# A change to a kernel

A Trainium2 kernel in Tile. Each change is traced through the code before it is run; then its result is given, and at the end why.

## The inputs

From the reference program:

~~~python
D_MODEL = 1024
BATCH = 1
SEQ = 256
DEPTH = 2
N_MIXERS = 2
N_META = 16
D_FF = 2816
CONV_WIDTH = 3
HEAD_DIM = 64
V_DIM = 2 * HEAD_DIM
N_HEADS = D_MODEL // (2 * HEAD_DIM)
ROT_DIM = HEAD_DIM // 4
ROPE_THETA = 500000.0
Q_BLOCK = 128
FRONT_PAD = Q_BLOCK - N_META
N_CONV_LAYERS = (DEPTH + N_MIXERS - 1) // N_MIXERS
N_ATTN_LAYERS = DEPTH // N_MIXERS
NORM_EPS = 1e-6
SUBLN_EPS = 1e-5
NEG_INF = -1e30
HGRN_HEADS = 4
HGRN_KEY = 128
HGRN_VAL = 128
HGRN_KW = HGRN_HEADS * HGRN_KEY
HGRN_VW = HGRN_HEADS * HGRN_VAL
HGRN_CHUNK = 64
POOL_WINDOWS = (2, 4, 8, 16)
POOL_GROUP = 128
POOL_WIDTH = POOL_GROUP * len(POOL_WINDOWS)
FOX_HEADS = 16
FOX_HEAD_DIM = 64
FOX_WIDTH = FOX_HEADS * FOX_HEAD_DIM
FOX_BLOCK = 128
EVEN_IN = 2 * HGRN_KW + 2 * HGRN_VW + 2 * POOL_WIDTH
EVEN_MIX = HGRN_VW + POOL_WIDTH
ODD_IN = 4 * FOX_WIDTH + FOX_HEADS
N_EVEN = (DEPTH + 1) // 2
N_ODD = DEPTH // 2
EPS = 1e-6
_drawn_inputs = setup_inputs
def setup_inputs(seed=0):
    out = dict(first_inputs(seed))
    for name, value in second_inputs(seed + 1).items():
        if name != "x":
            out[name + "_2"] = value
    return out
def setup_inputs(seed=0):
    import zlib
    import numpy as np
    out = dict(_drawn_inputs(seed))
    spreads = {}
    factors = {'attn_subln_g': 4.893,
     'ln_ffn2': 3.231,
     'norm_g_2': 5.641,
     'ada_b_2': 5.787,
     'hgrn_lb_2': 8.0,
     'hgrn_onorm_g_2': 8.0,
     'pool_scale_2': 8.0,
     'fox_b_f_2': 4.202,
     'fox_qnorm_g_2': 8.0,
     'fox_knorm_g_2': 8.0}
    for name, (base, spread) in spreads.items():
        noise = np.random.default_rng([zlib.crc32(name.encode()), seed]).standard_normal(out[name].shape)
        drawn = base * np.exp(spread * noise) if base else spread * noise
        out[name] = __import__('jax').numpy.asarray(drawn.astype(out[name].dtype))
    for name, factor in factors.items():
        out[name] = (out[name] * factor).astype(out[name].dtype)
    return out
~~~

## The kernel

This version passes the check below. Parts that the changes do not touch are left out, as marked.

~~~python
import math
from collections import deque
from contextlib import ExitStack
import numpy as np
import concourse.bass as bass
import concourse.tile as tile
from concourse import mybir
F32 = mybir.dt.float32
F32R = mybir.dt.float32r
BF16 = mybir.dt.bfloat16
U32 = mybir.dt.uint32
AF = mybir.ActivationFunctionType
BARS = True
WB, WA, WS = 2, 7, 12
ARS = AF.Abs_reciprocal_sqrt
ALU = mybir.AluOpType
AX = mybir.AxisListType
P = 128
D = 1024
KT = D // P
NMETA = 16
T = 272
TX = 256
DFF = 2816
FT = DFF // P
SUB = 16
UNIT = 8
NCHUNK = 201
NUNIT = 401
NH = 6
NL = 5
LAMBDA_INIT = 0.8 - 0.6 * math.exp(-0.3)
LEVELS = (1, 2, 4, 8, 16, 32, 64)
WINDOWS = (2, 4, 8, 16)
class Cols:
    def __init__(self):
        self.at, self.n = {}, 0
    def add(self, name, n):
        self.at[name] = (self.n, self.n + n)
        self.n += n
CV = Cols()
# ... lines 42 to 61 left out
CT = Cols()
# ... lines 63 to 70 left out
    def put(name, v):
        c, o = (CT, t) if name in CT.at else (CT2, t2)
        a, b = c.at[name]
        o[: v.shape[0], a:b] = v.reshape(v.shape[0], -1)
# ... lines 75 to 104 left out
class Weights:
    def __init__(self, nc, pool, src):
        self.nc, self.pool, self.src = nc, pool, src
        self.plan = []
        self.raw, self.h, self.l = {}, {}, {}
        self.c = self.hn = self.ln = 0
    def load(self, parts=(SUB,), between=None):
        t = self.pool.tile([P, SUB * P], F32, tag="raw", name=f"raw{self.c}", bufs=3)
        a = 0
        for n in parts:
            b = a + n * P
            self.nc.sync.dma_start(out=t[:, a:b], in_=self.src[self.c, :, a:b])
            a = b
            if between and (f := between.pop(0)):
                f()
        self.raw[self.c] = t
        self.c += 1
    def chunk(self, c):
        while self.c <= min(c + 1, NCHUNK - 1):
            self.load()
        return self.raw[c]
    def part(self, u):
        w = UNIT * P
        return self.chunk(u // 2)[:, (u % 2) * w : (u % 2 + 1) * w]
    def split(self, uh, ul):
        while self.hn <= min(uh, NUNIT - 1):
            u, self.hn = self.hn, self.hn + 1
            r = self.part(u)
            self.h[u] = self.pool.tile([P, UNIT * P], F32R, tag="wh", name=f"wh{u}", bufs=NH)
            self.nc.scalar.copy(self.h[u], r)
        while self.ln <= min(ul, NUNIT - 1):
            u, self.ln = self.ln, self.ln + 1
            r = self.part(u)
            self.l[u] = self.pool.tile([P, UNIT * P], F32R, tag="wl", name=f"wl{u}", bufs=NL)
            self.nc.vector.tensor_tensor(out=self.l[u], in0=r, in1=self.h[u].bitcast(F32), op=ALU.subtract)
    def ahead(self):
        u = (len(self.plan) - 1) // UNIT
        self.split(u + NH - 1, u + NL - 1)
    def half(self, a):
        if a == 0:
            self.h[0] = self.pool.tile([P, UNIT * P], F32R, tag="wh", name="wh0", bufs=NH)
            self.l[0] = self.pool.tile([P, UNIT * P], F32R, tag="wl", name="wl0", bufs=NL)
            self.hn = self.ln = 1
        s = slice(a * UNIT * P // 2, (a + 1) * UNIT * P // 2)
        r = self.part(0)[:, s]
        self.nc.scalar.copy(self.h[0][:, s], r)
        self.nc.vector.tensor_tensor(out=self.l[0][:, s], in0=r, in1=self.h[0][:, s].bitcast(F32), op=ALU.subtract)
    def take(self, key):
        i = len(self.plan)
        self.plan.append(key)
        u, s = divmod(i, UNIT)
        if s == 0 and u > 0:
            self.split(u + NH - 2, u + NL - 2)
        return self.h[u][:, s * P : (s + 1) * P], self.l[u][:, s * P : (s + 1) * P]
def build(tc, nc, ap, stop=99):
    V, A, G, PE, S = nc.vector, nc.scalar, nc.gpsimd, nc.tensor, nc.sync
    mult, add, sub = ALU.mult, ALU.add, ALU.subtract
    def stt(out, a, s, b, op0, op1, **k):
        V.scalar_tensor_tensor(out=out, in0=a, scalar=s, in1=b, op0=op0, op1=op1, **k)
    def tt(e, out, a, b, op):
        e.tensor_tensor(out=out, in0=a, in1=b, op=op)
    def ts(e, out, a, s1, op0, s2=None, op1=None):
        if op1 is None:
            e.tensor_scalar(out=out, in0=a, scalar1=s1, scalar2=None, op0=op0)
        else:
            e.tensor_scalar(out=out, in0=a, scalar1=s1, scalar2=s2, op0=op0, op1=op1)
    sets = {AF.Silu: "silu_and_others", AF.Sigmoid: "sigmoid_and_others", AF.Exp: "natural_log_exp_and_others", AF.Ln: "natural_log_exp_and_others", ARS: "abs_reciprocal_sqrt_and_small"}
    loaded = [None]
    def table(f):
        if f in sets and loaded[0] != sets[f]:
            loaded[0] = sets[f]
            A.preload_act_table_set(sets[f])
    def act(out, a, f, **k):
        table(f)
        A.activation(out=out, in_=a, func=f, **k)
    glob = tc.tile_pool(name="glob", bufs=1)
    psp = tc.tile_pool(name="psum", bufs=4, space=bass.MemoryType.PSUM)
    with glob as gp, psp as ps, tc.tile_pool(name="tmp", bufs=2) as tp, tc.manual_schedule():
        def acc(tag="acc"):
            return ps.tile([P, 512], F32, tag=tag, name=tag)
        block1 = ExitStack()
        bp = block1.enter_context(tc.tile_pool(name="block1", bufs=1))
        def tmp(tag, n=T, dt=F32, bufs=2, pool=None):
            return (pool or tp).tile([P, n], dt, tag=tag, name=tag, bufs=bufs)
        cv = gp.tile([P, CV.n], F32, name="cv")
        ct = gp.tile([P, CT.n], F32, name="ct")
        H = gp.tile([P, KT, T], F32, name="H")
        xh = gp.tile([P, KT, T], F32R, name="xh")
        xl = gp.tile([P, KT, T], F32R, name="xl")
        fs = bp.tile([P, KT, T], F32, name="fs")
        W = Weights(nc, gp, ap["wst"])
# ... lines 196 to 199 left out
        hk(0, 1)
        W.load((4, 4, 8), between=[None, lambda: hk(1, 4)])
        hk(4, KT)
        W.load()
        S.dma_start(out=ct, in_=ap["ctab"])
        S.dma_start(out=cv[:, lam0:], in_=ap["cvec"][:, lam0:])
        def cvc(name, j=0, n=1):
            a = CV.at[name][0] + j
            return cv[:, a : a + n]
        def ctc(name, a=0, n=None):
            lo, hi = CT.at[name]
            return ct[:, lo + a : (hi if n is None else lo + a + n)]
        ones, ident = ctc("ones"), ctc("ident")
        sm = gp.tile([P, 16], F32, name="sm")
        V.memset(sm[:, 0:1], 1e-6)
        V.memset(sm[:, 1:2], 1e-5)
        V.memset(sm[:, 2:3], D * 1e-6)
        eps6, eps5, epsD = (sm[:, i : i + 1] for i in range(3))
        half = gp.tile([P, 4 * KT], F32, name="half")
        for n, (i, w) in enumerate(((0, "ffn1"), (0, "ffn2"), (1, "ffn1"), (1, "ffn2"))):
            ts(V, half[:, n * KT : (n + 1) * KT], cvc(f"{w}{i}1", 0, KT), 0.5, mult)
        mod = gp.tile([P, 2, 24], F32, name="mod")
        idle = gp.tile([P, 512], BF16, name="idle")
        G.memset(idle, 0.0)
        def warm(n):
            if n:
                p = acc("m")
                for _ in range(n):
                    PE.matmul(p, idle[:, :P], idle, start=True, stop=True)
        def mm3(out, w, a, b, start, stop):
            PE.matmul(out, w[0], a, start=start, stop=False)
            PE.matmul(out, w[0], b, start=False, stop=False)
            PE.matmul(out, w[1], a, start=False, stop=stop)
        def ada(dp):
            cond = dp.tile([P, KT], F32, name="cond")
            act(cond, cvc("c", 0, KT), AF.Silu)
            w512 = 512
            steps = [(l, pc, k) for l in range(2) for pc in range(6) for k in range(KT)]
            raws = {}
            def load(i):
                if i < len(steps):
                    l, pc, k = steps[i]
                    t = dp.tile([P, w512], F32, tag="aw", name="aw", bufs=4)
                    S.dma_start(out=t, in_=ap["ada"][l, k * P : (k + 1) * P, pc * w512 : (pc + 1) * w512])
                    raws[i] = t
            load(0)
            load(1)
            for i, (l, pc, k) in enumerate(steps):
                load(i + 2)
                w = raws.pop(i)
                if k == 0:
                    am = dp.tile([P, w512], F32, tag="am", name="am", bufs=2)
                    ts(G, am, w, cond[:, 0:1], mult)
                else:
                    pr = dp.tile([P, w512], F32, tag="ap", name="apr", bufs=1)
                    ts(G, pr, w, cond[:, k : k + 1], mult)
                    tt(G, am, am, pr, add)
                if k == KT - 1:
                    yield
                    pm = acc("m")
                    for j in range(4):
                        PE.matmul(pm[:, j : j + 1], am[:, j * P : (j + 1) * P], ones[:, 0:1], start=True, stop=True)
                    tt(V, mod[:, l, pc * 4 : pc * 4 + 4], pm[:, 0:4], cvc(f"adab{l}", pc * 4, 4), add)
                yield
        def root(out, src, dim, epscol, direct):
            if direct:
                act(out, src, ARS, scale=1.0 / dim, bias=epscol)
            else:
                act(out, src, AF.Ln, scale=1.0 / dim, bias=epscol)
                act(out, out, AF.Exp, scale=-0.5)
        def rstd_stages(src, n, dim, eps, epscol, tag="r", newton=V, pool=None, direct=False):
            w = max(n, T)
            s, r0, v = (tmp(f"rs{i}", w, pool=pool, bufs=1 if pool else 2)[:, :n] for i in range(3))
            r = tmp(tag, w, pool=pool)[:, :n]
            root(r0, src, dim, epscol, direct)
            ts(V, s, src, 1.0 / dim, mult, eps, add)
            yield
            if newton is V:
                tt(V, v, r0, r0, mult)
                stt(v, v, -0.5, s, mult, mult)
                stt(r, v, 1.5, r0, add, mult)
            else:
                tt(G, v, r0, r0, mult)
                tt(G, v, v, s, mult)
                ts(G, v, v, -0.5, mult, 1.5, add)
                tt(G, r, v, r0, mult)
            return r
        def rstd(*a, **k):
            g = rstd_stages(*a, **k)
            while True:
                try:
                    next(g)
                except StopIteration as e:
                    return e.value
        class Stats:
            def __init__(self, n):
                self.n, self.k, self.last = n, 0, None
                self.sacc = tmp("sacc")[:, :n]
            def add(self, src, last=False):
                if self.k == 0:
                    act(self.sacc, src, AF.Square)
                else:
                    sq = tmp("sq", bufs=3)[:, : self.n]
                    act(sq, src, AF.Square)
                    if last:
                        self.last = sq
                    else:
                        tt(G, self.sacc, self.sacc, sq, add)
                self.k += 1
            def sums(self):
                pm = acc("m")[:, : self.n]
                PE.matmul(pm, ones, self.sacc, start=True, stop=self.last is None)
                if self.last is not None:
                    PE.matmul(pm, ones, self.last, start=False, stop=True)
                return pm
        def post_tile(st, p, k, tok, gpost):
            st.add(p, k == KT - 1)
            act(fs[:, k, tok], p, AF.Copy, scale=gpost[:, k : k + 1])
        def boundary(st, tok, gpre, last=False, prologue=False, dst=None):
            n = tok.stop - tok.start
            dst = dst or tok
            first = st is not None and not last
            if first:
                fg, hg, x0 = (tmp(t, bufs=1)[:, :n] for t in ("fg", "hg", "x0"))
                ts(G, fg, fs[:, 0, tok], gpre[:, 0:1], mult, -16.0, mult)
                ts(G, hg, H[:, 0, tok], gpre[:, 0:1], mult)
            if st is not None:
                warm(WB)
                src = st.sums()
                warm(WA)
                r0, v, r = (tmp(t)[:, :n] for t in ("rs1", "rs2", "r"))
                act(r0, src, ARS, scale=1.0, bias=epsD)
                if first:
                    tt(G, fg, fg, r0, mult)
                tt(V, v, r0, r0, mult)
                stt(v, src, D * 1e-6, v, add, mult)
                if first:
                    stt(fg, v, 3.0, fg, sub, mult)
                stt(r, v, 3.0, r0, sub, mult)
                if first:
                    tt(V, xh[:, 0, dst], fg, hg, add)
                    tt(G, x0, fg, hg, add)
            pre = Stats(n)
            def update(k):
                h = H[:, k, tok]
                if st is not None:
                    t = tmp("bt", bufs=3)[:, :n]
                    stt(t, fs[:, k, tok], -16.0, r, mult, mult)
                    tt(V, h, h, t, add)
                return h
            def low(k):
                if first and k == 0:
                    tt(G, xl[:, 0, dst], x0, xh[:, 0, dst].bitcast(F32), sub)
                else:
                    stt(xl[:, k, dst], H[:, k, tok], gpre[:, k : k + 1], xh[:, k, dst].bitcast(F32), mult, sub)
            for k in range(first, KT):
                h = update(k)
                if first and k == 1:
                    low(0)
                if not last:
                    act(xh[:, k, dst], h, AF.Copy, scale=gpre[:, k : k + 1])
                    if prologue and k < 2:
                        W.half(k)
                    elif prologue and k % 2 == 0:
                        W.split(k // 2, 0)
                    if k > first:
                        low(k - 1)
                    if prologue and k and k % 2 == 0:
                        W.split(0, k // 2)
                pre.add(h, last and k == KT - 1)
            if not last:
                low(KT - 1)
            if first:
                pre.add(update(0))
            if prologue:
                W.split(NH - 2, NL - 2)
            return pre
        def pre_rstd(pre, n, direct=False):
            return rstd(pre.sums(), n, D, 1e-6, eps6, tag="rpre", direct=direct)
        active = []
        def slot():
            for g in list(active):
                if next(g, 1) == 1:
                    active.remove(g)
        def dense(keys, rhs, n, tag="acc"):
            p = acc(tag)[:, :n]
            for k, key in enumerate(keys):
                a, b = rhs(k)
                mm3(p, W.take(key), a, b, k == 0, k == len(keys) - 1)
                if k == 3 and active:
                    slot()
            return p
        def dense_group(keysets, rhs, n, order=None, tags=("acc",) * 4):
            pl = [acc(tags[i])[:, :n] for i in range(len(keysets))]
            nk = len(keysets[0])
            order = order or list(range(nk))
            for i, k in enumerate(order):
                a, b = rhs(k)
                if i:
                    for p, keys in zip(pl, keysets):
                        mm3(p, W.take(keys[k]), a, b, False, i == nk - 1)
                else:
                    ws = [W.take(keys[k]) for keys in keysets]
                    for part in range(2):
                        for p, w in zip(pl, ws):
                            PE.matmul(p, w[part], a, start=part == 0, stop=False)
                    for p, w in zip(pl, ws):
                        PE.matmul(p, w[0], b, start=False, stop=False)
                if active:
                    slot()
            return pl
        def xrhs(tok):
            return lambda k: (xh[:, k, tok], xl[:, k, tok])
        def ready_rhs(oh, ol, ready):
            def rhs(k):
                while k not in ready:
                    slot()
                return oh[:, k], ol[:, k]
            return rhs
        side = deque()
        def side_step():
            if side:
                try:
                    next(side[0])
                except StopIteration:
                    side.popleft()
        def ffn(i, name, tok, pre, gpost):
            n = tok.stop - tok.start
            with tc.tile_pool(name="ffn", bufs=1) as fp:
                hh = fp.tile([P, FT, n], F32R, name="hh")
                hl = fp.tile([P, FT, n], F32R, name="hl")
                gu = lambda half, j: [(f"{name}_w_gu", i, k, half * FT + j) for k in range(KT)]
                x = xrhs(tok)
                state = {}
                def part1(j, pg, pu):
                    t1 = tmp("f1", pool=bp)[:, :n]
                    tt(V, t1, pg, r, mult)
                    s = tmp("f2", pool=bp)[:, :n]
                    act(s, t1, AF.Silu)
                    tt(G, s, s, r, mult)
                    state[j] = (s, pu)
                def part2(j):
                    s, pu = state.pop(j)
                    hid = tmp("f3", pool=bp)[:, :n]
                    tt(V, hid, s, pu, mult)
                    act(hh[:, j], hid, AF.Copy)
                    tt(V, hl[:, j], hid, hh[:, j].bitcast(F32), sub)
                first = dense_group([gu(0, 0), gu(1, 0), gu(0, 1), gu(1, 1)], x, n, tags=("acc", "m", "acc", "m"))
                for j in range(2, FT):
                    pg = dense(gu(0, j), x, n)
                    side_step()
                    if j == 2:
                        r = pre_rstd(pre, n, True)
                    pu = dense(gu(1, j), x, n, "m")
                    if j == 2:
                        part1(0, first[0], first[1])
                        part1(1, first[2], first[3])
                        part2(0)
                    part1(j, pg, pu)
                    part2(j - 1)
                table(ARS)
                part2(FT - 1)
                st = Stats(n)
                for m in range(KT):
                    p = dense([(f"{name}_w_down", i, k, m) for k in range(FT)], lambda k: (hh[:, k], hl[:, k]), n)
                    if m == KT - 1:
                        W.ahead()
                    post_tile(st, p, m, tok, gpost)
                    side_step()
                return st
        def out_proj(wname, rhs, n, finish, order=None, mid=None):
            keys = lambda m: [(wname, 0, k, m) for k in range(KT)]
            for m, p in enumerate(dense_group([keys(m) for m in range(4)], rhs, n, order)):
                finish(m, p)
            for m in range(4, KT):
                p = dense(keys(m), rhs, n)
                if m == KT - 2 and mid:
                    table(mid)
                if m == KT - 1:
                    W.ahead()
                finish(m, p)
        def conv(pre):
            tok = slice(0, T)
            with tc.tile_pool(name="conv", bufs=1) as cp:
                oh = cp.tile([P, KT, T], F32R, name="oh")
                ol = cp.tile([P, KT, T], F32R, name="ol")
                ub = [cp.tile([P, T + 2], F32, name=f"ub{j}") for j in range(2)]
# ... lines 487 to 511 left out
                def start(*a):
                    g = evac(*a)
                    next(g)
                    active.append(g)
                first = dense_group([keys(0, 0), keys(1, 0), keys(2, 0), keys(0, 1)], x, T)
                for j in range(1, KT):
                    pb = dense(keys(0, j), x, T) if j > 1 else first.pop()
                    slot()
                    if j == 1:
                        r = pre_rstd(pre, T, True)
                    pc = dense(keys(1, j), x, T, "m")
                    slot()
# ... lines 524 to 528 left out
                st = Stats(T)
                out_proj("conv_w_out", lambda k: (oh[:, k], ol[:, k]), T, lambda m, p: post_tile(st, p, m, tok, cvc("mix01", 0, KT)))
                return st
        def diff_attention(pre):
            full, tok = slice(0, T), slice(NMETA, T)
            chunks = ((0, 16), (16, 128), (144, 128))
            with tc.tile_pool(name="attn", bufs=1) as cp:
                oh = cp.tile([P, KT, TX], F32R, name="aoh")
                ol = cp.tile([P, KT, TX], F32R, name="aol")
                identb = cp.tile([P, P], BF16, name="identb")
                trib = cp.tile([P, P], BF16, name="trib")
                V.tensor_copy(identb, ident)
                V.tensor_copy(trib, ctc("tri"))
                C = cp.tile([P, T], F32, name="ropec")
                Sn = cp.tile([P, T], F32, name="ropes")
                lam = cp.tile([P, 4], F32, name="lam")
                lt = cp.tile([P, 64], F32, name="lamt")
                for e in range(2):
                    tt(V, lt, cvc("lam", e * 128, 64), cvc("lam", e * 128 + 64, 64), mult)
                    V.tensor_reduce(out=lam[:, e : e + 1], in_=lt, axis=AX.X, op=add)
                act(lam[:, 0:2], lam[:, 0:2], AF.Exp)
                tt(V, lam[:, 2:3], lam[:, 1:2], lam[:, 0:1], sub)
                ts(V, lam[:, 2:3], lam[:, 2:3], -LAMBDA_INIT, add)
                nlam = lam[:, 2:3]
                sg = cp.tile([P, 1], F32, name="sg")
                ts(V, sg, cvc("subg"), 1.0 - LAMBDA_INIT, mult)
                swap = [i + 8 if i < 8 else i - 8 if i < 16 else i for i in range(32)]
                def raw(p, n, tag):
                    t = cp.tile([P, n], F32, tag=tag + "0", name=tag + "0", bufs=2)
                    act(t, p, AF.Copy)
                    return t
                def rope(t, tk, n, tag, e=G):
                    sh = tmp("sh", pool=cp)[:, :n]
                    V.stream_shuffle(out=sh, in_=t, mask=swap)
                    out = cp.tile([P, n], F32, tag=tag + "2", name=tag + "2", bufs=2)
                    tt(e, out, t, C[:, tk], mult)
                    tt(e, sh, sh, Sn[:, tk], mult)
                    tt(e, out, out, sh, add)
                    return out
                vts = {}
                def values(h, v):
# ... lines 570 to 577 left out
                    vt = cp.tile([P, 3 * P], F32, tag="vt", name="vt", bufs=2)
# ... lines 579 to 583 left out
                def key(h, k0):
                    yield
                    ks[h] = rope(k0, full, T, "k")
                def head(h, q0):
# ... lines 588 to 594 left out
                    ex0 = cp.tile([P, 2, 144], F32, tag="ex0", name="ex0", bufs=2)
                    ex1 = cp.tile([P, 2, T], F32, tag="ex1", name="ex1", bufs=2)
                    st4 = cp.tile([P, 12], F32, tag="st4", name="st4", bufs=2)
# ... lines 598 to 630 left out
                    at = cp.tile([P, 3 * P], F32, tag="at", name="at", bufs=3)
                    am = cp.tile([16, 2 * P], F32, tag="atm", name="atm", bufs=3)
# ... lines 633 to 642 left out
                    sq = cp.tile([P, TX], F32, tag="osq", name="osq", bufs=1)
                    act(sq, po, AF.Square)
                    o = cp.tile([P, TX], F32, tag="o", name="o", bufs=2)
# ... lines 646 to 665 left out
                def value(h, p):
                    v = cp.tile([P, T], F32, tag="v", name="v", bufs=2)
                    tt(V, v, p, r, mult)
                    active.append(values(h, v))
# ... lines 670 to 705 left out
        A2 = gp.tile([P, 2, KT], F32, name="A2")
        sh2 = gp.tile([P, KT, 2], F32, name="sh2")
        def modulation(l):
            stt(A2[:, l], mod[:, l, KT : 2 * KT], 1.0, cvc(f"ng{l}", 0, KT), add, mult)
            V.tensor_copy(sh2, mod[:, l, :KT].unsqueeze(2).to_broadcast([P, KT, 2]))
            act(xh[:, :, 0:2], sh2, AF.Copy)
            tt(V, xl[:, :, 0:2], sh2, xh[:, :, 0:2].bitcast(F32), sub)
        def scaled(p, r):
            cc = tmp("cc", 1, bufs=6)
            V.tensor_copy(cc, p[:, 0:1])
            t = tmp("ev", TX, bufs=3)
            tt(V, t, p[:, cols2], r, mult)
            return t, cc
        def evac(p, r, use):
            t, cc = scaled(p, r)
            def later():
                yield
                use(t, cc)
            g = later()
            next(g)
            active.append(g)
        def even_mixer(pre):
            with tc.tile_pool(name="even", bufs=1) as cp:
                inner = ExitStack()
                hp = inner.enter_context(tc.tile_pool(name="hgrn", bufs=1))
                new = lambda name, *shape, dt=F32, **k: cp.tile([P, *shape], dt, name=name, **k)
                newh = lambda name, *shape, dt=F32, **k: hp.tile([P, *shape], dt, name=name, **k)
                lev = newh("lev", len(LEVELS), P)
                cnt = new("cnt", 4, TX)
                pw = new("pw", 4, P)
                a, b = CT2.at["lev"]
                S.dma_start(out=lev, in_=ap["ctab2"][:, a:b])
                a, b = CT2.at["cnt"]
                S.dma_start(out=cnt, in_=ap["ctab2"][:, a:b])
                S.dma_start(out=pw, in_=ap["poolw"])
                oh, ol = new("eoh", KT, TX, dt=F32R), new("eol", KT, TX, dt=F32R)
                ready = set()
                sga, sgb = new("sga", 4, TX), new("sgb", 4, TX)
                kk, cum, q = newh("kk", 4, TX), newh("cum", 4, TX), newh("hq", 4, TX)
                vt = new("hvt", 4, 2, P)
                pm = new("hpm", 4, 2, P)
                pc = new("hpc", 4, P)
                pads = [new(f"pad{i}", 16 + TX) for i in range(4)]
                for t in pads:
                    G.memset(t[:, :16], 0.0)
                pads = [pads[:3], [pads[3]] + pads[1:3]]
                reset = newh("reset", 4 * TX, tag="hx", bufs=4)
                G.memset(reset, 1.0)
                G.memset(reset.rearrange("p (c t) -> p c t", t=64)[:, :, 0:1], 0.0)
                lbt = new("lbt", 6, 4)
                rows = [cvc(f"lb{i}", 0, 4) for i in range(3)]
                tt(V, lbt[:, 0], rows[0], rows[1], ALU.max)
                tt(V, lbt[:, 0], lbt[:, 0], rows[2], ALU.max)
                for i in range(3):
                    tt(V, lbt[:, 1 + i], rows[i], lbt[:, 0], sub)
                act(lbt[:, 1:4], lbt[:, 1:4], AF.Exp)
                tt(V, lbt[:, 4], lbt[:, 1], lbt[:, 2], add)
                tt(V, lbt[:, 4], lbt[:, 4], lbt[:, 3], add)
                V.reciprocal(out=lbt[:, 4], in_=lbt[:, 4])
                tt(V, lbt[:, 4], lbt[:, 4], lbt[:, 1], mult)
                ts(V, lbt[:, 5], lbt[:, 4], -1.0, mult, 1.0, add)
                lb, oml = lbt[:, 4], lbt[:, 5]
                keys = lambda j: [("even_w_in_2", 0, k, j) for k in range(KT)]
                flat = lambda t: t.rearrange("p h t -> p (h t)")
                done = {"q": 0, "levels": 0, "v": 0, "norms": 0}
                silu, raw = set(), []
                def split_o(k, o):
                    act(oh[:, k], o, AF.Copy)
                    yield
                    tt(V, ol[:, k], o, oh[:, k].bitcast(F32), sub)
                    ready.add(k)
                def pooled(j, pads, e):
                    yield
                    w, a = 1, 0
                    while w < WINDOWS[j]:
                        b = 1 if a != 1 else 2
                        tt(e, pads[b][:, 16:], pads[a][:, 16:], pads[a][:, 16 - w : 16 - w + TX], add)
                        a, w = b, 2 * w
                    t = new("pl", TX, tag="pl", bufs=3)
                    tt(e, t, pads[a][:, 16:], cnt[:, j], mult)
                    tt(e, t, t, pads[0][:, 16:], sub)
                    for _ in range(4):
                        yield
# ... lines 789 to 798 left out
                def gates():
# ... lines 800 to 821 left out
                    hp2 = inner.enter_context(tc.tile_pool(name="hgrn_out", bufs=1))
# ... lines 823 to 826 left out
                def sides(e, x, m, side, src):
                    v4 = lambda t: t.rearrange("p h (b two m) -> p (h b) two m", two=2, m=m)
                    tt(e, v4(x)[:, :, side], v4(x)[:, :, side], v4(src)[:, :, side], mult)
# ... lines 830 to 874 left out
                def scores(hh, a, b):
                    p = acc("m")
                    for i in range(4):
                        h, s = 2 * hh + i // 2, slice(i % 2 * P, (i % 2 + 1) * P)
                        PE.matmul(p[:, i * P : (i + 1) * P], a[:, h, s], b[:, h, s], start=True, stop=True)
                    return pm[:, 2 * hh : 2 * hh + 2].rearrange("p h c t -> p (h c) t"), p.rearrange("p (i t) -> p i t", t=P)
                def diagonal():
                    while done["q"] < 4:
                        yield
                    for hh in range(2):
                        out, pv = scores(hh, kk, q)
                        tt(V, out, pv, ident.unsqueeze(1).to_broadcast([P, 4, P]), mult)
                def values(h, it):
                    yield
                    pt = acc("m")
                    for c in range(2):
                        PE.transpose(pt[:, c * P : (c + 1) * P], it[:, c * P : (c + 1) * P], ident)
                    act(vt[:, h].rearrange("p c t -> p (c t)"), pt[:, :TX], AF.Copy)
                    done["v"] += 1
                def gating():
                    while raw:
                        part, h = raw.pop(0)
                        t = (sga if part == 3 else sgb)[:, h]
                        act(t, t, AF.Silu)
                        silu.add((part, h))
                        yield
                def heads(h0, hp2):
# ... lines 902 to 907 left out
                    sq = hp2.tile([P, 2 * TX], F32, tag="hsq", name="hsq", bufs=2)
                    act(sq, po, AF.Square)
                    o = hp2.tile([P, 2 * TX], F32, tag="ho", name="ho", bufs=2)
# ... lines 911 to 948 left out
                        active.append(pooled(h, pads[h % 2], G))
                    else:
                        late = done["norms"] == 2
                        act((sga if part == 3 else sgb)[:, h], t, AF.Silu if late else AF.Identity, bias=cc)
                        silu.add((part, h)) if late else raw.append((part, h))
                fs4 = dense_group([keys(4 + h) for h in range(4)], x2, N2)
                early = [dense(keys(0), x2, N2, "m")]
                r = pre_rstd(pre, TX, True)
                early.append(dense(keys(1), x2, N2, "m"))
                for h in range(4):
                    t, cc = scaled(fs4[h], r)
                    act(cum[:, h], t, AF.Sigmoid, bias=cc)
                active.append(gates())
                for j in (0, 1, 2, 3, 8, 9, 10, 11, 12, 13, 14, 15, 20, 21, 22, 23, 19, 18, 17, 16):
# ... lines 963 to 967 left out
                def low(m):
                    stt(xl[:, m, cols2], H[:, m, tok2], A2[:, 1, m : m + 1], xh[:, m, cols2].bitcast(F32), mult, sub)
                def finish(m, p):
                    table(AF.Ln)
                    h = H[:, m, tok2]
                    stt(h, p, mod[:, 0, 2 * KT + m : 2 * KT + m + 1], h, mult, add)
                    if stop > 6:
                        g = A2[:, 1, m : m + 1]
                        if m:
                            low(m - 1)
                        act(xh[:, m, cols2], h, AF.Copy, scale=g)
                        pre.add(h)
                        if m == KT - 1:
                            low(m)
# ... lines 982 to 985 left out
        def odd_mixer(pre):
            with tc.tile_pool(name="odd", bufs=1) as cp:
                new = lambda name, *shape, dt=F32, **k: cp.tile([P, *shape], dt, name=name, **k)
                oh, ol = new("ooh", KT, TX, dt=F32R), new("ool", KT, TX, dt=F32R)
                ready = set()
                sg = new("osg", KT, TX)
                selr = cp.tile([16, 16 * P], F32R, name="selr")
                a, b = CT2.at["sel"]
                G.dma_start(out=selr, in_=ap["ctab2"][:16, a:b])
                identb, trib = new("oidentb", P, dt=BF16), new("otrib", P, dt=BF16)
                V.tensor_copy(identb, ident)
                V.tensor_copy(trib, ctc("tri"))
                qg8 = new("qg8", 1)
                ts(V, qg8, cvc("qg"), 0.125, mult)
                row = lambda name, n=TX, dt=F32: cp.tile([16, n], dt, name=name)
                z, mn, e, u, cf = row("z"), row("mn"), row("e"), row("u"), row("cf")
                on = row("on")
                G.memset(on, 1.0)
                nch, ncl = row("nch", 384, F32R), row("ncl", 384, F32R)
                cq = new("cq", 2, 16)
                blk = ctc("blk")
                def log_forget(t, cc):
                    act(cc[:16], cc[:16], AF.Identity, bias=cvc("bf")[:16])
                    act(z, t[:16], AF.Identity, bias=cc[:16])
                    stt(mn, z, -1.0, z, mult, ALU.min)
                    act(e, mn, AF.Exp)
                    ts(V, u, e, 1.0, add)
                    act(mn, u, AF.Ln)
                    stt(e, u, -1.0, e, add, sub)
                    stt(z, z, 0.0, mn, ALU.min, sub)
                    tt(V, z, z, e, add)
                    V.tensor_tensor_scan(out=cf, data0=on, data1=z, initial=0.0, op0=mult, op1=add)
# ... lines 1018 to 1020 left out
                def log_forget_tokens():
                    p = acc("m")
                    for tl in range(2):
                        PE.transpose(p[:, tl * 16 : tl * 16 + 16], cf[:, tl * P : (tl + 1) * P], ident[:16, :16])
                    V.tensor_copy(cq.rearrange("p c h -> p (c h)"), p[:, :32])
                vts = {}
                def values(j, v):
                    yield
                    pt = acc("m")
                    for c in range(2):
                        PE.transpose(pt[:, c * P : (c + 1) * P], v[:, c * P : (c + 1) * P], ident)
                    vt = new("fvt", 2, P, tag="fvt", bufs=3)
                    act(vt.rearrange("p c t -> p (c t)"), pt[:, :TX], AF.Copy)
                    yield
                    vts[j] = vt
# ... lines 1036 to 1120 left out
                def value(j):
                    def use(t, cc):
                        v = new("fv", TX, tag="fv", bufs=2)
                        act(v, t, AF.Identity, bias=cc)
                        active.append(values(j, v))
                    evac(dense(keys(2 * KT + j), x2, N2), r, use)
                    slot()
# ... lines 1128 to 1130 left out
                    def use(t, cc, part, qk=qk, sq=sq):
                        act(sq[:, part], t, AF.Square, bias=cc)
                        act(qk[:, part], t, AF.Identity, bias=cc)
# ... lines 1134 to 1140 left out
                def finish(m, p):
                    h = H[:, m, tok2]
                    stt(h, p, mod[:, 1, 2 * KT + m : 2 * KT + m + 1], h, mult, add)
                    S.dma_start(out=ap["out"][:, m], in_=h)
                out_proj("odd_w_out_2", ready_rhs(oh, ol, ready), TX, finish)
                assert not active
        full, tok = slice(0, T), slice(NMETA, T)
        side.append(ada(bp))
        warm(WS)
        pre = boundary(None, full, cvc("ffn100", 0, KT), prologue=True)
        st = ffn(0, "ffn1", full, pre, half[:, 0:KT])
        if stop <= 1:
            boundary(st, full, None, True)
        else:
            pre = boundary(st, full, cvc("mix00", 0, KT))
            st = conv(pre)
        if stop == 2:
            boundary(st, full, None, True)
        if stop > 2:
            pre = boundary(st, full, cvc("ffn200", 0, KT))
            st = ffn(0, "ffn2", full, pre, half[:, KT : 2 * KT])
            pre = boundary(st, full, cvc("ffn110", 0, KT))
            st = ffn(1, "ffn1", full, pre, half[:, 2 * KT : 3 * KT])
            if stop == 3:
                boundary(st, full, None, True)
        if stop > 3:
            pre = boundary(st, full, cvc("mix10", 0, KT))
            st = diff_attention(pre)
            if stop == 4:
                boundary(st, tok, None, True)
        if stop > 4:
            pre = boundary(st, tok, cvc("ffn210", 0, KT))
            st = ffn(1, "ffn2", tok, pre, half[:, 3 * KT :])
            while side:
                side_step()
            if stop == 5:
                boundary(st, tok, None, True)
            else:
                modulation(0)
                pre = boundary(st, tok, A2[:, 0], dst=cols2)
        while side:
            side_step()
# ... lines 1183 to 1194 left out
    def put(name, v):
        a, b = CV.at[name]
        cvec[: v.shape[0], a:b] = v
# ... lines 1198 to 1226 left out
def pack_weights(x, plan):
    names = sorted({(k[0], k[1]) for k in plan})
    tiles = {}
    for n, i in names:
        w = np.asarray(x[n])[i]
        if w.shape[1] % P:
            w = np.pad(w, ((0, 0), (0, P - w.shape[1] % P)))
        tiles[n, i] = w.reshape(w.shape[0] // P, P, w.shape[1] // P, P)
    wst = np.zeros((NCHUNK, P, SUB, P), np.float32)
    for i, (n, l, k, m) in enumerate(plan):
        wst[i // SUB, :, i % SUB] = tiles[n, l][k, :, m]
    return wst.reshape(NCHUNK, P, SUB * P)
def program(stop=99):
    import concourse.bacc as bacc
    nc = bacc.Bacc("TRN2", target_bir_lowering=False, num_devices=1)
    shapes = {
        "xT": (P, KT, T),
        "cvec": (P, CV.n),
        "ctab": (P, CT.n),
        "ctab2": (P, CT2.n),
        "ada": (2, D, 3 * D),
        "poolw": (P, 4, P),
        "wst": (NCHUNK, P, SUB * P),
    }
    ap = {n: nc.dram_tensor(n, s, F32, kind="ExternalInput").ap() for n, s in shapes.items()}
    ap["out"] = nc.dram_tensor("out", (P, KT, TX), F32, kind="ExternalOutput").ap()
    with tile.TileContext(nc) as tc:
        plan = build(tc, nc, ap, stop)
    return nc, plan
def kernel(**inputs):
    from concourse.bass_utils import run_bass_kernel_spmd
    nc, plan = program()
    arrays = pack_inputs(inputs)
    arrays["wst"] = pack_weights(inputs, plan)
    r = run_bass_kernel_spmd(nc, [arrays], core_ids=[0])
    o = r.results[0]["out"]
    return np.ascontiguousarray(o.transpose(2, 1, 0).reshape(1, TX, D))
~~~

## The check

Each version is built for the chip and then run in the instruction-level simulator with its race detector on. The run must end, and the outputs must be finite and agree with the reference within bounds. A version can fail by a data race, a semaphore race, a deadlock, NaN or inf, wrong values, a read of memory that it has not written, or a refusal by the build. The simulator fills memory that was never written with NaN and refuses most reads of bytes that still belong to an earlier tile. Tile gives a tile its slot at its first write; tiles of one tag take their slots in the order in which the code first writes them, while other ready work may be reordered; a deadlock over slots is found when the kernel is built.

## Change 1, to the kernel above

~~~diff
--- before.py
+++ after.py
@@ -11,7 +11,7 @@
 U32 = mybir.dt.uint32
 AF = mybir.ActivationFunctionType
 BARS = True
-WB, WA, WS = 2, 7, 12
+WB, WA, WS = 4, 14, 24
 ARS = AF.Abs_reciprocal_sqrt
 ALU = mybir.AluOpType
 AX = mybir.AxisListType
@@ -219,7 +219,7 @@
         for n, (i, w) in enumerate(((0, "ffn1"), (0, "ffn2"), (1, "ffn1"), (1, "ffn2"))):
             ts(V, half[:, n * KT : (n + 1) * KT], cvc(f"{w}{i}1", 0, KT), 0.5, mult)
         mod = gp.tile([P, 2, 24], F32, name="mod")
-        idle = gp.tile([P, 512], BF16, name="idle")
+        idle = gp.tile([P, 256], BF16, name="idle")
         G.memset(idle, 0.0)
         def warm(n):
             if n:
@@ -261,6 +261,33 @@
                         PE.matmul(pm[:, j : j + 1], am[:, j * P : (j + 1) * P], ones[:, 0:1], start=True, stop=True)
                     tt(V, mod[:, l, pc * 4 : pc * 4 + 4], pm[:, 0:4], cvc(f"adab{l}", pc * 4, 4), add)
                 yield
+        identb, trib = gp.tile([P, P], BF16, name="identb"), gp.tile([P, P], BF16, name="trib")
+        lam, lt = gp.tile([P, 4], F32, name="lam"), tmp("bt", bufs=3)[:, :64]
+        lbt = gp.tile([P, 6, 4], F32, name="lbt")
+        nlam, sg, qg8 = lam[:, 2:3], lam[:, 3:4], sm[:, 3:4]
+        lb, oml = lbt[:, 4], lbt[:, 5]
+        def mixer_constants():
+            V.tensor_copy(identb, ident)
+            V.tensor_copy(trib, ctc("tri"))
+            ts(V, sg, cvc("subg"), 1.0 - LAMBDA_INIT, mult)
+            ts(V, qg8, cvc("qg"), 0.125, mult)
+            for e in range(2):
+                tt(V, lt, cvc("lam", e * 128, 64), cvc("lam", e * 128 + 64, 64), mult)
+                V.tensor_reduce(out=lam[:, e : e + 1], in_=lt, axis=AX.X, op=add)
+            rows = [cvc(f"lb{i}", 0, 4) for i in range(3)]
+            tt(V, lbt[:, 0], rows[0], rows[1], ALU.max)
+            tt(V, lbt[:, 0], lbt[:, 0], rows[2], ALU.max)
+            for i in range(3):
+                tt(V, lbt[:, 1 + i], rows[i], lbt[:, 0], sub)
+            act(lam[:, 0:2], lam[:, 0:2], AF.Exp)
+            act(lbt[:, 1:4], lbt[:, 1:4], AF.Exp)
+            tt(V, lam[:, 2:3], lam[:, 1:2], lam[:, 0:1], sub)
+            ts(V, lam[:, 2:3], lam[:, 2:3], -LAMBDA_INIT, add)
+            tt(V, lbt[:, 4], lbt[:, 1], lbt[:, 2], add)
+            tt(V, lbt[:, 4], lbt[:, 4], lbt[:, 3], add)
+            V.reciprocal(out=lbt[:, 4], in_=lbt[:, 4])
+            tt(V, lbt[:, 4], lbt[:, 4], lbt[:, 1], mult)
+            ts(V, lbt[:, 5], lbt[:, 4], -1.0, mult, 1.0, add)
         def root(out, src, dim, epscol, direct):
             if direct:
                 act(out, src, ARS, scale=1.0 / dim, bias=epscol)
@@ -320,7 +347,7 @@
             dst = dst or tok
             first = st is not None and not last
             if first:
-                fg, hg, x0 = (tmp(t, bufs=1)[:, :n] for t in ("fg", "hg", "x0"))
+                fg, hg, x0 = (tmp(t, pool=bp)[:, :n] for t in ("f1", "f2", "f3"))
                 ts(G, fg, fs[:, 0, tok], gpre[:, 0:1], mult, -16.0, mult)
                 ts(G, hg, H[:, 0, tok], gpre[:, 0:1], mult)
             if st is not None:
@@ -423,7 +450,7 @@
                     next(side[0])
                 except StopIteration:
                     side.popleft()
-        def ffn(i, name, tok, pre, gpost):
+        def ffn(i, name, tok, pre, gpost, between=None):
             n = tok.stop - tok.start
             with tc.tile_pool(name="ffn", bufs=1) as fp:
                 hh = fp.tile([P, FT, n], F32R, name="hh")
@@ -457,10 +484,14 @@
                         part2(0)
                     part1(j, pg, pu)
                     part2(j - 1)
-                table(ARS)
+                if between is None:
+                    table(ARS)
                 part2(FT - 1)
                 st = Stats(n)
                 for m in range(KT):
+                    if m == 1 and between:
+                        between()
+                        table(ARS)
                     p = dense([(f"{name}_w_down", i, k, m) for k in range(FT)], lambda k: (hh[:, k], hl[:, k]), n)
                     if m == KT - 1:
                         W.ahead()
@@ -535,23 +566,8 @@
             with tc.tile_pool(name="attn", bufs=1) as cp:
                 oh = cp.tile([P, KT, TX], F32R, name="aoh")
                 ol = cp.tile([P, KT, TX], F32R, name="aol")
-                identb = cp.tile([P, P], BF16, name="identb")
-                trib = cp.tile([P, P], BF16, name="trib")
-                V.tensor_copy(identb, ident)
-                V.tensor_copy(trib, ctc("tri"))
                 C = cp.tile([P, T], F32, name="ropec")
                 Sn = cp.tile([P, T], F32, name="ropes")
-                lam = cp.tile([P, 4], F32, name="lam")
-                lt = cp.tile([P, 64], F32, name="lamt")
-                for e in range(2):
-                    tt(V, lt, cvc("lam", e * 128, 64), cvc("lam", e * 128 + 64, 64), mult)
-                    V.tensor_reduce(out=lam[:, e : e + 1], in_=lt, axis=AX.X, op=add)
-                act(lam[:, 0:2], lam[:, 0:2], AF.Exp)
-                tt(V, lam[:, 2:3], lam[:, 1:2], lam[:, 0:1], sub)
-                ts(V, lam[:, 2:3], lam[:, 2:3], -LAMBDA_INIT, add)
-                nlam = lam[:, 2:3]
-                sg = cp.tile([P, 1], F32, name="sg")
-                ts(V, sg, cvc("subg"), 1.0 - LAMBDA_INIT, mult)
                 swap = [i + 8 if i < 8 else i - 8 if i < 16 else i for i in range(32)]
                 def raw(p, n, tag):
                     t = cp.tile([P, n], F32, tag=tag + "0", name=tag + "0", bufs=2)
@@ -752,19 +768,6 @@
                 reset = newh("reset", 4 * TX, tag="hx", bufs=4)
                 G.memset(reset, 1.0)
                 G.memset(reset.rearrange("p (c t) -> p c t", t=64)[:, :, 0:1], 0.0)
-                lbt = new("lbt", 6, 4)
-                rows = [cvc(f"lb{i}", 0, 4) for i in range(3)]
-                tt(V, lbt[:, 0], rows[0], rows[1], ALU.max)
-                tt(V, lbt[:, 0], lbt[:, 0], rows[2], ALU.max)
-                for i in range(3):
-                    tt(V, lbt[:, 1 + i], rows[i], lbt[:, 0], sub)
-                act(lbt[:, 1:4], lbt[:, 1:4], AF.Exp)
-                tt(V, lbt[:, 4], lbt[:, 1], lbt[:, 2], add)
-                tt(V, lbt[:, 4], lbt[:, 4], lbt[:, 3], add)
-                V.reciprocal(out=lbt[:, 4], in_=lbt[:, 4])
-                tt(V, lbt[:, 4], lbt[:, 4], lbt[:, 1], mult)
-                ts(V, lbt[:, 5], lbt[:, 4], -1.0, mult, 1.0, add)
-                lb, oml = lbt[:, 4], lbt[:, 5]
                 keys = lambda j: [("even_w_in_2", 0, k, j) for k in range(KT)]
                 flat = lambda t: t.rearrange("p h t -> p (h t)")
                 done = {"q": 0, "levels": 0, "v": 0, "norms": 0}
@@ -952,8 +955,8 @@
                         act((sga if part == 3 else sgb)[:, h], t, AF.Silu if late else AF.Identity, bias=cc)
                         silu.add((part, h)) if late else raw.append((part, h))
                 fs4 = dense_group([keys(4 + h) for h in range(4)], x2, N2)
+                r = pre_rstd(pre, TX, True)
                 early = [dense(keys(0), x2, N2, "m")]
-                r = pre_rstd(pre, TX, True)
                 early.append(dense(keys(1), x2, N2, "m"))
                 for h in range(4):
                     t, cc = scaled(fs4[h], r)
@@ -992,11 +995,6 @@
                 selr = cp.tile([16, 16 * P], F32R, name="selr")
                 a, b = CT2.at["sel"]
                 G.dma_start(out=selr, in_=ap["ctab2"][:16, a:b])
-                identb, trib = new("oidentb", P, dt=BF16), new("otrib", P, dt=BF16)
-                V.tensor_copy(identb, ident)
-                V.tensor_copy(trib, ctc("tri"))
-                qg8 = new("qg8", 1)
-                ts(V, qg8, cvc("qg"), 0.125, mult)
                 row = lambda name, n=TX, dt=F32: cp.tile([16, n], dt, name=name)
                 z, mn, e, u, cf = row("z"), row("mn"), row("e"), row("u"), row("cf")
                 on = row("on")
@@ -1158,7 +1156,7 @@
             boundary(st, full, None, True)
         if stop > 2:
             pre = boundary(st, full, cvc("ffn200", 0, KT))
-            st = ffn(0, "ffn2", full, pre, half[:, KT : 2 * KT])
+            st = ffn(0, "ffn2", full, pre, half[:, KT : 2 * KT], mixer_constants)
             pre = boundary(st, full, cvc("ffn110", 0, KT))
             st = ffn(1, "ffn1", full, pre, half[:, 2 * KT : 3 * KT])
             if stop == 3:
~~~

### Trace

1. Hunks in order.
- a. `WB, WA, WS` go from 2, 7, 12 to 4, 14, 24: trip counts of `warm`, PSUM tag "m".
- b. `idle` shrinks from [128, 512] to [128, 256] bf16; `warm` itself is not edited.
- c. New tiles in `gp`: `identb`, `trib`, `lam`, `lbt`; `lt` from tag "bt" in `tp` (bufs 3); views `nlam`, `sg`, `qg8 = sm[:, 3:4]`, `lb`, `oml`; new function `mixer_constants`.
- d. `fg, hg, x0` move to tags "f1", "f2", "f3" of `bp`, bufs 2.
- e. `ffn` gains `between`, called at `m == 1` of the down projection; `table(ARS)` moves after it.
- f. `diff_attention` loses its local constants.
- g. `even_mixer` loses `lbt`.
- h. `pre_rstd` moves ahead of the first `early` dense, PSUM tag "m".
- i. `odd_mixer` loses `identb`, `trib`, `qg8`.
- j. The second `ffn` call passes `mixer_constants`.

2. Hunks a and b, the operands of `warm`. The lines are `p = acc("m")` and `PE.matmul(p, idle[:, :P], idle, start=True, stop=True)`. `acc` returns `ps.tile([P, 512], F32, tag=tag, name=tag)`, so the output is 128 partitions by 512 columns, unsliced. Before the change the stationary operand was [128, 128] and the moving operand [128, 512]. The Trainium skill, page "TensorE: Matmul & The Clock Gate", defines the product as `lhsT.T @ rhs`, with one moving column streamed per output column. [128, 128].T times [128, 512] gives [128, 512], equal to `p`.

3. The same line after the change. The stationary operand `idle[:, :P]` is still in bounds, 128 of 256 columns. The moving operand `idle` is now [128, 256], so the product is [128, 256]. Does any hunk narrow `p`? The hunk ends at the context lines `def warm(n):` and `if n:`; the next hunk starts in `ada`. The body keeps `p` at 512 columns. Every other printed matmul slices its output to the moving width: `acc(tag)[:, :n]` in `dense`, `pm[:, j : j + 1]` with `ones[:, 0:1]` in `ada`. The doubled counts keep the streamed columns constant, 12 × 512 = 24 × 256 = 6144, which shows the moving width was halved. The instruction has an output of 512 columns and a moving operand of 256: the shapes describe no matmul.

4. Is it reached? The main body runs `side.append(ada(bp))`, which only creates the generator, then `warm(WS)` with n = 24. `if n:` holds, and trip 0 issues the mismatched matmul. This is the first matmul traced in the printed program, before the prologue `boundary`. It occurs on every schedule, at build time, as an operand that does not fit the instruction.

5. Hunk c, `lt` in tag "bt". The tile is [128, 272] fp32, bufs 3, the same as `t = tmp("bt", bufs=3)` in `update`. It gets its slot at the first write, `tt(V, lt, ...)`, inside the second `ffn`. Before that, two boundaries with `st` set each write 8 "bt" tiles, each read at once by `tt(V, h, h, t, add)`. `lt` is write number 17; it is written and reduced for e = 0 and e = 1, then dead. The next boundary's third `t` takes its slot after the second reduce, which depends on nothing later. No cycle over slots forms there.

6. Hunk c, writers before readers. `identb`, `trib`: written by the two copies. `lam[:, 0:2]`: the two reduces, then Exp; column 2 by the subtract; column 3 by `ts(V, sg, ...)`. The Exp reads only columns 0 and 1. `sm[:, 3:4]`: written by `ts(V, qg8, ...)`, column 3 of 16, beside eps columns 0 to 2. `lbt` rows 0 to 5 are written in the old order. All of it is traced in the second `ffn`, before `diff_attention`, `even_mixer` and `odd_mixer`. Operands are SBUF on VectorE and ScalarE, all starting at partition 0. `odd_mixer` rebinds `sg = new("osg", KT, TX)` locally and `even_mixer` uses `sga`, `sgb`, so the outer `sg` serves attention only. `lt`, `lam` and `lbt` live in `tp` and `gp`, which outlast `block1`. The readers in head, gates and pair are left out.

7. Hunk e, tables. At j = 21 the loaded set is the Silu one. With `between` set, `part2(FT - 1)` and `post_tile` at m = 0 run Copy and Square, neither in `sets`. The Trainium skill, page "ScalarE: Activation LUTs", says cheap functions such as copy appear in every set and that the compiler back end places a load before any activation that needs one. At m = 1 the Exp calls load the exp set through `act`, then `table(ARS)` restores the set for the next boundary. A `side_step` of `ada` after m = 0 issues no activation beyond its first step, so the order holds.

8. Hunk d. "f1", "f2", "f3" are [128, 272] fp32 with 2 slots, in `boundary` and in `ffn`. In `boundary`, `fg` and `hg` are written by GpSimd first, `x0` later; `fg` and `hg` die at `tt(G, x0, fg, hg, add)`, `x0` at `low(0)`. The slots they need held `t1`, `s` and `hid` of j = 20 or earlier, all consumed by `part2(20)`. In the next `ffn` at j = 2, `part1(0)`, `part1(1)`, `part2(0)`, `part1(2)` hold at most two "f2" tiles: s0 takes the other slot, s1 takes the slot of `hg`, already read. The last boundary with `first` true, `boundary(st, tok, A2[:, 0], dst=cols2)`, is traced before `block1.close()`, so `bp` is open there.

9. Hunk h, tag "m" with 4 slots. New write order: `pm` of `sums`, early 0, early 1. `pm` is read by `root` and `ts(V, s, src, ...)` and freed. `fs4` holds all 4 "acc" slots until `scaled` reads them with `r`, which now depends only on `pm`. Three "m" tiles fit in 4 slots, and no weight key changes order, so `plan` is unchanged.

10. Space. `gp` gains 256 + 256 + 32 + 96 bytes per partition and loses 512; `tp` loses 3 × 1088 bytes. The total falls. Hunks f, g, i remove only producers replaced in step 6, with no manual waits among them.

11. Weighing. Steps 5 to 10 close: the moved constants are written before use and the shared tags form no cycle. The fault of steps 3 and 4 is certain on every schedule and is met first, at `warm(WS)`, while the program is traced. The forecast is a refusal by the build for a matmul whose output is [128, 512] and whose moving operand is [128, 256].

Verdict before the run: the build refuses it (chance of passing: 7 in 100).

### Result

The version was refused by the build.

~~~text
AssertionError: matmul output free dimension mismatch: expected 256 (rhs free dimension), but got 512
  line 1256, in kernel: nc, plan = program()
  line 1252, in program: plan = build(tc, nc, ap, stop)
  line 1147, in build: warm(WS)
  line 228, in warm: PE.matmul(p, idle[:, :P], idle, start=True, stop=True)
~~~

## Trying a fix

Steps 3 and 4 found this fault. In the message, 256 is the free size of `idle`, the moving operand, and 512 that of `p`, which `acc("m")` returns whole. `warm(WS)` reaches it first. The repair gives `warm` an output 256 columns wide, which keeps the smaller `idle` and the doubled counts.

~~~diff
--- before.py
+++ after.py
@@ -224,5 +224,5 @@
         def warm(n):
             if n:
-                p = acc("m")
+                p = acc("m")[:, :256]
                 for _ in range(n):
                     PE.matmul(p, idle[:, :P], idle, start=True, stop=True)
~~~

The slice makes the output [128, 256], equal to the product of `idle[:, :P]` and `idle`, at all three calls of `warm`. It stays inside one PSUM bank and nothing reads it. The remaining risk is a fault that the refusal hid: the shared tags "bt", "f1", "f2" and "f3", or a left-out line that reads a moved constant. Steps 5 to 10 found none in the printed lines. Chance of passing: 82 in 100.

The patched version passed the check.

The run confirms that an output of 256 columns satisfies the build, and the outputs then agree within bounds; the patched version was not run on a chip. The patch cures the fault for the check and gives up nothing of the change: it adds no order and keeps the smaller `idle` and the doubled counts. The other printed matmuls need no such mend. The run tested the remaining hunks together, so none is proven alone.

## Why change 1 failed

The rule that decides the case comes from the build's message: an ordinary matmul's output must have as many free columns as its moving operand, `rhs`. The Trainium skill, page "TensorE: Matmul & The Clock Gate", agrees, since it defines the product as `lhsT.T @ rhs`. Before the change the unsliced output was safe only because `idle` was as wide as the tile that `acc` returns.

On a chip. The build refuses this version, so no program exists and nothing reaches a chip.

The trace in hindsight. The forecast was right, and by the cause that the message reports. Steps 3 and 4 decided it, and both hold.

Step 8 is false in one clause: "j = 20 or earlier" holds for a `boundary` that directly follows an `ffn`. By the printed lines, at the boundary after `diff_attention` the two slots of each tag last held the tile of j = 21 and the previous boundary's `fg`, `hg` or `x0`. Those tiles have been read by then, so the conclusion of the step stands.

Step 6 rested on readers in left-out lines (head, gates, pair), as it said. The patched version keeps every other hunk and passed, so in the simulator the hunks of steps 5 to 10 work together. The trace named no second fault, and the run showed none.

To carry over. When a change resizes a tile that a matmul takes as its moving operand or as its output, check every unedited matmul that names it: in an ordinary matmul such as these, the output operand must have as many free columns as the moving operand, whether either is sliced or taken whole.
